# A change to a kernel

A Trainium2 kernel in raw Bass. Each change is traced through the code before it is run; then its result is given, and at the end why.

## The inputs

From the reference program:

~~~python
D_MODEL = 1024
BATCH = 1
SEQ = 256
DEPTH = 2
DEC_BATCH = 8
DEC_SEQ = 4
PAST_LEN = 256
PAGE_SIZE = 128
HEAD_DIM = 64
N_HEADS_A = D_MODEL // HEAD_DIM
MOBA_BLOCK = 256
MOBA_TOPK = 3
MOBA_QCHUNK = 128
DIL_GROUPS = ((128, 1), (512, 4), (2048, 16))
N_GROUPS_B = len(DIL_GROUPS)
N_HEADS_B = D_MODEL // (2 * HEAD_DIM)
W_MAX = max(w for w, _ in DIL_GROUPS)
ROT_DIM = HEAD_DIM // 4
ROPE_THETA = 500000.0
ATTN_SCALE = HEAD_DIM ** -0.5
D_FF = 2816
N_EXPERTS = 8
TOP_K = 2
D_FF_EXPERT = 3584
MOE_BLOCK = 128
N_A_LAYERS = DEPTH // 2
N_B_LAYERS = DEPTH - N_A_LAYERS
N_DENSE = (DEPTH + 1) // 2
N_MOE = DEPTH // 2
RMS_EPS = 1e-6
kernel_name = 'yoco_moba_dilated_moe_step'
~~~

The reference program's inputs, by name, type and shape:

~~~text
x_prompt: float32 [1, 256, 1024]
x_sample: float32 [8, 4, 1024]
cache_a_k: float32 [1, 20, 128, 16, 64]
cache_a_v: float32 [1, 20, 128, 16, 64]
cache_b_k: float32 [8, 256, 8, 64]
cache_b_v: float32 [8, 256, 8, 64]
page_table: int32 [8, 2]
norm_attn_a: float32 [1, 1024]
w_qkv_a: float32 [1, 1024, 3072]
qnorm_a: float32 [1, 64]
knorm_a: float32 [1, 64]
w_o_a: float32 [1, 1024, 1024]
norm_kv_b: float32 [1024]
w_kv_b: float32 [1024, 1024]
knorm_b: float32 [64]
norm_attn_b: float32 [1, 1024]
w_q_b: float32 [1, 1024, 1536]
qnorm_b: float32 [1, 64]
w_o_b: float32 [1, 512, 1024]
norm_ffn: float32 [2, 1024]
w_gu_dense: float32 [1, 1024, 5632]
w_down_dense: float32 [1, 2816, 1024]
w_router: float32 [1, 1024, 8]
w_gu_moe: float32 [1, 8, 1024, 7168]
w_down_moe: float32 [1, 8, 3584, 1024]
~~~

## The kernel

This version passes the check below. Parts that the changes do not touch are left out, as marked.

~~~python
import concourse.bass as bass
from concourse import mybir
from contextlib import ExitStack
F32 = mybir.dt.float32
F32R = mybir.dt.float32r
I32 = mybir.dt.int32
ALU = mybir.AluOpType
ACT = mybir.ActivationFunctionType
AXX = mybir.AxisListType.X
AXXY = mybir.AxisListType.XY
P = 128
D = 1024
KD = D // P
SEQ = 256
NSEQ, QLEN = 8, 4
NSAMP = NSEQ * QLEN
T = SEQ + NSAMP
PAST = 256
# ... lines 19 to 21 left out
HA, HB, GB = 16, 8, 3
# ... lines 23 to 55 left out
MASK_A = 384 + 2 * NSAMP
REGION = 98176
MASK_B = GB * 384 + 2 * GB * T
NBLK = NE + OVER
P_, S_ = "p", "s"
UNITS_A = [(P_, 0), (S_, 0), (P_, 1), (S_, 1), (P_, 2), (S_, 2), (P_, 3), (P_, 4), (P_, 5), (S_, 3), (P_, 6), (P_, 7)]
UNITS_B = [(P_, 0), (S_, 0), (P_, 1), (S_, 1), (P_, 2), (P_, 3)]
def unit_jobs(units):
    jobs, of = [], []
    for kind, i in units:
        of.append(list(range(len(jobs), len(jobs) + (2 if kind == P_ else 1))))
        jobs += [(kind, 2 * i), (kind, 2 * i + 1)] if kind == P_ else [(kind, i)]
    return jobs, of
def build_program(nc, io):
    ctx = ExitStack()
    with ctx:
# ... lines 72 to 74 left out
        def sem(name):
            if name not in named:
                named[name] = ctx.enter_context(nc.semaphore(name))
            return named[name]
# ... lines 79 to 87 left out
        def at(name, off, shape, dt=F32):
# ... lines 89 to 110 left out
        def attention(tag, nh, ng, nmask, off):
            b = dict(tag=tag, nh=nh, ng=ng, nj=nh // 2, nq=ng * nh // 2, w=nh * DH)
            b["units"], b["ps"] = off["units"], off["ps"]
            b["jobs"], b["of"] = unit_jobs(off["units"])
            b["qT"] = at(f"qT_{tag}", off["q"], [P, b["nq"], T])
            b["ohi"] = at(f"ohi_{tag}", off["q"], [P, b["nj"], T], F32R)
            b["olo"] = at(f"olo_{tag}", off["k"], [P, b["nj"], T], F32R)
            b["kT"] = at(f"kT_{tag}", off["k"], [P, b["nj"], T])
# ... lines 119 to 122 left out
            b["keys"] = [in_raw(o, 4 * T, 4) if r else at(f"keys{i}_{tag}", o, [P, 4, T])[:, :, :] for i, (r, o) in enumerate(off["keys"])]
            b["keys_after"] = [(o + 4 * 4 * T - 1) // (4 * PIECE) if r else None for r, o in off["keys"]]
            b["vraw_after"] = [(o + 4 * 1024 - 1) // (4 * PIECE) if r else None for r, o in off["vraw"]]
            b["kring"], b["vring"] = len(b["keys"]), len(b["vraw"])
            b["qrow"] = b["nj"] * 32
            b["qblk"] = at(f"qblk_{tag}", off["qblk"], [P, ng * 4 * b["qrow"] + 32])
            b["p"] = at(f"p_{tag}", off["p"], [P, b["ps"], ng, 384])
# ... lines 130 to 135 left out
        KS, VS, RS = 4 * 4 * T, 4 * 1024, 4 * PIECE
        A = attention("a", HA, 1, MASK_A, dict(
            q=0, k=9216, v=18432, p=49152, pt=2, st=55296, vT=58368, qblk=58368, pvs=62592, spt=64640, mask=96384, ps=4, units=UNITS_A,
            keys=[(False, 67712), (False, 67712 + KS), (True, 2 * RS), (True, 2 * RS + KS), (True, 2 * RS + 2 * KS)] + [(False, 30720 + KS * i) for i in range(4)],
            vraw=[(False, 80000 + VS * i) for i in range(4)] + [(True, 4 * RS + VS * i) for i in range(4)]))
        B = attention("b", HB, GB, MASK_B, dict(
            q=0, k=13824, v=18432, pt=0, pvs=27648, p=49152, vT=62976, st=29696, qblk=78848, spt=85120, mask=86656, ps=4, units=UNITS_B,
            keys=[(True, 2 * RS + KS * i) for i in range(4)] + [(False, 30720 + KS * i) for i in range(4)],
            vraw=[(True, 2 * RS + 4 * KS + VS * i) for i in range(3)] + [(False, 67584 + VS * i) for i in range(2)]))
        A["rs"], B["rs"] = at("rs_a", 76928, [P, 2, T]), rs
        A["z0"], B["z0"] = 0, 2 * (A["nj"] // 4)
        A["group_landed"], B["group_landed"] = 128, 256
        A["pieces"], A["nrot"], A["nv"] = 0, 16, 8
        B["pieces"], B["nrot"], B["nv"] = QKV_P + WO_P + GU_P + DN_P, 16, 4
        A["score_banks"], A["pt_banks"], A["pv_banks"], A["s_bank"] = (0, 1, 7, 5), (2,), (3, 4), 6
        B["score_banks"], B["pt_banks"], B["pv_banks"], B["s_bank"] = (0, 1, 2, 5, 7), (3,), (4,), 6
        V_BANKS = (4, 6)
        def score_unit(b, k, g):
            t = next(i for i, js in enumerate(b["of"]) if k in js)
            first, n = b["of"][t][0], len(b["of"][t])
            return b["ng"] * first + n * g + k - first
        def score_bank(b, k, g):
            return b["score_banks"][score_unit(b, k, g) % len(b["score_banks"])]
        def masked_place(b, unit):
            return next(b["ng"] * k + g + 1 for k in range(len(b["jobs"])) for g in range(b["ng"]) if score_unit(b, k, g) == unit)
        def pt_bank(b, k):
            return ps[b["pt_banks"][k % len(b["pt_banks"])]]
        def pv_out(b, j):
            return ps[b["pv_banks"][j % len(b["pv_banks"])]][:, 0:SEQ]
# ... lines 165 to 168 left out
        def job_at(b, k):
            return b["jobs"][k] if 0 <= k < len(b["jobs"]) else ("", 0)
        def exped_count(b, k):
            return sum(2 if kind == P_ else 1 for kind, _ in b["jobs"][:k + 1])
        def scored_count(b, k):
            return b["ng"] * (k + 1)
        def sample_scored(b, z):
            return scored_count(b, b["jobs"].index((S_, z)))
        A["dest"] = [A["qT"][:, i] for i in range(8)] + [A["kT"][:, i] for i in range(8)]
        B["dest"] = [B["kT"][:, i] for i in range(4)] + [B["qT"][:, i] for i in range(12)]
# ... lines 179 to 231 left out
        hi_ready, pieces_split, pieces_used = sem("hi_ready"), sem("pieces_split"), sem("pieces_used")
# ... lines 233 to 235 left out
        def load_piece(eng, p, src):
            if p >= RAW:
                eng.wait_ge(pieces_split, p - RAW + 1)
# ... lines 239 to 242 left out
                eng.wait_ge(pieces_used, p - SPL + 1)
            nc.scalar.activation(whi[:, p % SPL, 0:size], raw[:, p % RAW, 0:size], ACT.Copy).then_inc(hi_ready, 1)
        def split_lo(eng, p, size):
            eng.wait_ge(hi_ready, p + 1)
            nc.vector.tensor_tensor(wlo[:, p % SPL, 0:size], raw[:, p % RAW, 0:size],
                                    whi[:, p % SPL, 0:size].bitcast(F32), ALU.subtract).then_inc(pieces_split, 1)
        def three(out, lh, ll, rh, rl, start, stop):
            nc.tensor.matmul(out, lh, rh, start=start, stop=False)
            nc.tensor.matmul(out, lh, rl, start=False, stop=False)
            return nc.tensor.matmul(out, ll, rh, start=False, stop=stop)
        def tile_sem(tiles, m):
            return pieces_used if m % tiles[1] == tiles[1] - 1 else tile_done
        def tile_count(tiles, m):
            p0, per, tiles0 = tiles
            if m % per == per - 1:
                return p0 + m // per + 1
            return tiles0 + (m // per) * (per - 1) + m % per + 1
        G0, F0 = CONST["g_attn_a"][0], CONST["featsum"][0]
        NORMS = dict(norm_a=0, norm_f=1, norm_b=2, norm_b2=3)
        NORM_BANK = dict(norm_a=7, norm_f=3, norm_b=7)
        def norm_count(tag, k):
            return KD * NORMS[tag] + k + 1
        P_WO = QKV_P
        P_GU = P_WO + WO_P
        P_DN = P_GU + GU_P
        P_WOB = PRE - WOB_P
        tiles_a = (0, 2, 0)
        tiles_wo = (P_WO, 2, 12)
        tiles_gu = (P_GU, 2, 16)
        tiles_b = (B["pieces"], 2, 38)
        tiles_wob = (P_WOB, 4, 48)
        block = ctx.enter_context(nc.Block())
        def gain(name, k):
            a, _ = CONST[name]
            return cst[:, a + k:a + k + 1]
        def last_piece(b, i):
            end = b["pieces"] + (b["nrot"] + b["nv"]) // 2 + 2
            return max(p for p in range(end) if p % RAW == i)
        def key_load(eng, b, n):
            tg, slot = b["tag"], n % b["kring"]
            z, groups = n // 4, b["nj"] // 4
            seq, lo = 4 * (z // groups) + n % 4, 512 * (z % groups)
            loaded = sem(f"keys_loaded{z}")
            if n >= b["kring"]:
                eng.wait_ge(sem(f"scored_{tg}"), sample_scored(b, (n - b["kring"]) // 4))
            elif b["keys_after"][slot] is not None:
                eng.wait_ge(pieces_split, last_piece(b, b["keys_after"][slot]) + 1)
            if b is A:
                for j in range(2):
                    pg = eng.value_load(pgt[0:1, 2 * seq + j:2 * seq + j + 1], min_val=0, max_val=NPHYS - 1)
                    eng.dma_start(b["keys"][slot][:, :, P * j:P * j + P],
# ... lines 294 to 299 stand in the diff
            eng.dma_start(xT[:, :, :], io["xT"]).then_inc(sem("x_loaded"), 16)
            eng.dma_start(cst[:, F0:F0 + P], io["const"][:, F0:F0 + P]).then_inc(sem("sum_loaded"), 16)
            for p in range(2):
                load_piece(eng, p, W[p])
            for lo, hi in ((0, F0), (F0 + P, G0)):
                eng.dma_start(cst[:, lo:hi], io["const"][:, lo:hi]).then_inc(sem("const_loaded"), 16)
            for p in range(2, RAW):
                load_piece(eng, p, W[p])
            eng.dma_start(A["mask"][:, :], io["mask_a"]).then_inc(sem("mask_loaded_a"), 16)
            eng.wait_ge(sem("pages_loaded"), 16)
            for n in range(2):
                key_load(eng, A, n)
            for p in range(RAW, P_WO + 2):
                load_piece(eng, p, W[p])
            for n in range(2, 5):
                key_load(eng, A, n)
            eng.wait_ge(sem("normed_a"), A["nrot"] + A["nv"])
            for n in range(5, 2 * A["nj"]):
                key_load(eng, A, n)
            eng.wait_ge(sem("scored_a"), sample_scored(A, A["nj"] // 2 - 1))
            for p in range(P_WO + 2, P_WO + WO_P):
                load_piece(eng, p, W[p])
            eng.wait_ge(sem("spv_done_a"), 2 * A["nj"])
            for p in range(P_WO + WO_P, PRE):
                load_piece(eng, p, W[p])
                if p == P_DN:
                    eng.wait_ge(sem("zeros_ready"), 1)
                    eng.dma_start(o_rows[NBLK], zeros[:, :, :]).then_inc(sem("out_stored"), 16)
            def expert_piece(e, q):
                lo, hi = P * EXP_AT[q], P * EXP_AT[q + 1]
                return io["w_moe"][bass.ds(e, 1), lo:hi].rearrange("e (p n) -> p e n", p=P)
            def expert_load(n, q, e):
                slot, size = q % RING, EXP_SIZE[q % PER]
                eng.dma_start(wexp[:, slot:slot + 1, 0:size], expert_piece(e, q % PER)).then_inc(exp_loaded[slot], 16)
            for q in range(2):
                eng.wait_ge(pieces_split, PRE - RAW + q + 1)
                expert_load(0, q, 0)
            for n in range(4):
                key_load(eng, B, n)
            eng.wait_ge(sem("normed_b"), B["nrot"] + B["nv"])
            for n in range(4, 2 * B["nj"]):
                key_load(eng, B, n)
            eng.wait_ge(sem("scored_b"), sample_scored(B, 0))
            eng.wait_ge(sem("spv_done_b"), 2 * B["nj"])
            for q in range(2, RING):
                if q < RAW:
                    eng.wait_ge(pieces_split, PRE - RAW + q + 1)
                else:
                    eng.wait_ge(pieces_used, PRE - SPL + (q - RAW) % SPL + 1 if q < RAW + SPL else PRE)
                expert_load(0, q, 0)
# ... lines 350 to 385 left out
        def _(eng):
# ... lines 387 to 394 left out
            def store_keys(b, out):
                k0 = 8 if b is A else 0
                for half in range(2):
                    lo, hi = b["nj"] // 2 * half, b["nj"] // 2 * (half + 1)
                    eng.wait_ge(sem(f"finished_{b['tag']}"), k0 + hi)
                    eng.dma_start(out[P * lo:P * hi, :].rearrange("(j p) t -> p j t", p=P), b["kT"][:, lo:hi, :])\
                        .then_inc(sem(f"k_stored_{b['tag']}"), 16)
            def clear_queries(b):
                nc.gpsimd.memset(b["qblk"][:, :], 0.0).then_inc(sem(f"qblk_{b['tag']}"), 1)
            def store_values(b, out):
                eng.wait_ge(sem(f"vtok_done_{b['tag']}"), b["nj"])
                eng.dma_start(out[0:SEQ, :].rearrange("(b p) n -> p b n", p=P), b["vtok"][:, 0:2, :]).then_inc(sem(f"v_stored_{b['tag']}"), 16)
                eng.dma_start(out[SEQ:T, :], b["vtok"][0:NSAMP, 2, :]).then_inc(sem(f"v_stored_{b['tag']}"), 16)
            def value_load(b, n):
                tg, slot = b["tag"], n % b["vring"]
                z, groups = n // 4, b["nj"] // 4
                seq, lo = 4 * (z // groups) + n % 4, 512 * (z % groups)
                loaded = sem(f"vraw_loaded{z}")
                if n >= b["vring"]:
                    eng.wait_ge(sem(f"spv_done_{tg}"), n - b["vring"] + 1)
                elif b["vraw_after"][slot] is not None:
                    eng.wait_ge(pieces_split, last_piece(b, b["vraw_after"][slot]) + 1)
                if b is A:
                    for j in range(2):
                        pg = eng.value_load(pgt[0:1, 2 * seq + j:2 * seq + j + 1], min_val=0, max_val=NPHYS - 1)
                        eng.dma_start(b["vraw"][slot][:, j, :], io["cache_a_v"][0][bass.ds(pg, 1), :, lo:lo + 512]
                                      .rearrange("a p n -> p (a n)")).then_inc(loaded, 16)
                else:
                    eng.dma_start(b["vraw"][slot], io["cache_b_v"][seq].rearrange("(j p) n -> p j n", p=P)).then_inc(loaded, 32)
            eng.wait_ge(sem("const_loaded"), 32)
            for r in range(A["nrot"]):
                cosine(A, r)
                if 8 <= r < 12:
                    value_load(A, r - 8)
            for n in range(4, A["vring"]):
                value_load(A, n)
            store_keys(A, io["ak"])
            eng.wait_ge(sem("vtok_turned_a"), 4)
            clear_queries(A)
            for n in range(A["vring"], 2 * A["nj"]):
                value_load(A, n)
            store_values(A, io["av"])
            def norm_add(tag, before):
                for k in range(1, KD):
                    if k == 1:
                        eng.wait_ge(sem("norm_squared"), norm_count(tag, 0) - KD // 2)
                    else:
                        eng.wait_ge(sem("norm_added"), before + k - 1)
                    eng.wait_ge(sem("norm_squared"), norm_count(tag, k) - KD // 2)
                    nc.gpsimd.tensor_tensor(sq[:, 0], sq[:, 0], sq[:, k], ALU.add).then_inc(sem("norm_added"), 1)
            eng.dma_start(rw[:, :, :], io["w_router"][0].rearrange("(k p) e -> p k e", p=P)).then_inc(sem("router_loaded"), 16)
            norm_add("norm_f", 0)
            nc.gpsimd.memset(zeros[:, :, :], 0.0).then_inc(sem("zeros_ready"), 1)
            eng.wait_ge(sem("zeros_ready"), 1)
            for i in range(NBLK):
                eng.dma_start(h_rows[i], zeros[:, :, :]).then_inc(sem("cleared"), 16)
            for i in range(NE, NBLK):
                eng.dma_start(o_rows[i], zeros[:, :, :]).then_inc(sem("cleared"), 16)
            norm_add("norm_b", KD - 1)
            eng.wait_ge(sem("added_dn"), KD)
            eng.wait_ge(sem("out_stored"), 16)
            eng.wait_ge(sem("cleared"), 16 * (NBLK + OVER))
            eng.dma_start(B["mask"][:, :], io["mask_b"]).then_inc(sem("mask_loaded_b"), 16)
            for r in range(B["nrot"]):
                cosine(B, r)
                if r == 12:
                    store_keys(B, io["bk"])
            eng.wait_ge(sem("normed_b"), B["nrot"])
# ... lines 463 to 468 stand in the diff
                eng.wait_ge(sem("exped_b"), exped_count(B, k))
                for g in range(1, GB):
                    if g >= 2:
                        eng.wait_ge(sem("group_step"), (GB - 2) * k + g - 1)
# ... lines 473 to 479 stand in the diff
                        value_load(B, n)
            store_values(B, io["bv"])
            for k in range(1, KD):
                if k == 1:
                    eng.wait_ge(sem("row_squared"), 1)
                else:
                    eng.wait_ge(sem("row_added"), k - 1)
                eng.wait_ge(sem("row_squared"), k + 1)
                nc.gpsimd.tensor_tensor(sq[:, 0], sq[:, 0], sq[:, k], ALU.add).then_inc(sem("row_added"), 1)
            eng.wait_ge(sem("rows_ready"), 6)
            eng.wait_ge(sem("route_ready"), 2)
            for c in range(3):
                w = TB[c][1]
                for i in range(2):
                    for j in range(4):
                        nc.gpsimd.indirect_dma_start(h_parts, bass.IndirectOffsetOnAxis(ap=rowi[0:w, i, c, j:j + 1], axis=0),
                                                     htok[0:w, c, 256 * j:256 * j + 256], None).then_inc(sem("rows_moved"), 16)
            eng.wait_ge(sem("rows_moved"), 384)
            eng.wait_ge(sem("last_stored"), 16)
            for i in range(2):
                for c, (t0, w) in enumerate(TB):
                    for j in range(4):
                        nc.gpsimd.indirect_dma_start(mixed[i][0:w, c, 256 * j:256 * j + 256], None, o_parts,
                                                     bass.IndirectOffsetOnAxis(ap=rowi[0:w, 2 + i, c, j:j + 1], axis=0)).then_inc(sem("rows_moved"), 16)
            for b in "ab":
                eng.wait_ge(sem(f"k_stored_{b}"), 32)
                eng.wait_ge(sem(f"v_stored_{b}"), 32)
        @block.tensor
        def _(eng):
            eng.wait_ge(sem("sum_loaded"), 16)
            def take(p):
                eng.wait_ge(pieces_split, p + 1)
            def norm_sum(tag, k):
                if k < KD // 2:
                    eng.wait_ge(sem("norm_squared"), k + 1)
                else:
                    eng.wait_ge(sem("x_squared"), k - KD // 2 + 1)
                ins = nc.tensor.matmul(ps[7][:, 0:T], con("featsum"), sq[:, k], start=k == 0, stop=k == KD - 1)
                if k == KD - 1:
                    ins.then_inc(sem("norm_summed"), 1)
            def norm_total(tag, added):
                eng.wait_ge(sem("norm_added"), added)
                nc.tensor.matmul(ps[NORM_BANK[tag]][:, 0:T], con("featsum"), sq[:, 0], start=True, stop=True).then_inc(sem("norm_summed"), 1)
            def first_tile():
                eng.wait_ge(hi_ready, 1)
                for k in range(KD):
                    eng.wait_ge(sem("norm_lo_ready"), norm_count("norm_a", k))
                    nc.tensor.matmul(ps[0][:, 0:T], whi[:, 0, 2 * k * P:2 * k * P + P], hh[:, k], start=k == 0, stop=False)
                    nc.tensor.matmul(ps[0][:, 0:T], whi[:, 0, 2 * k * P:2 * k * P + P], hl[:, k], start=False, stop=False)
                take(0)
# ... lines 530 to 533 left out
            def project(b, tiles, sources):
                nrot, nt = b["nrot"], b["nrot"] + b["nv"]
                fresh = set()
                for m in range(nt + 2):
                    if m == 0 and b is A:
                        first_tile()
                        fresh.add("norm_a")
                    elif m < nt:
                        if m % 2 == 0:
                            take(b["pieces"] + m // 2)
                        if m >= 4:
                            eng.wait_ge(sem(f"normed_{b['tag']}"), m - 3)
                        elif b is B:
                            eng.wait_ge(sem("added_dn"), m + 5)
                        name, xh, xl = sources(m)
                        piece = b["pieces"] + m // 2
# ... lines 550 to 557 left out
                        if m == 0 and b is B:
                            norm_total("norm_b", 2 * KD - 2)
                    if m % 4 == 0 and 1 <= m // 4 <= nrot // 4:
# ... lines 561 to 567 left out
                    if 0 <= m - 2 < nrot:
# ... lines 569 to 574 left out
                    if m % 2 == 1 and 0 <= m - 7 < nrot:
                        r = m - 7
                        eng.wait_ge(sem(f"head_factor_{b['tag']}"), r // 4 + 1)
                        if r >= 2:
                            eng.wait_ge(sem(f"finished_{b['tag']}"), r)
# ... lines 580 to 583 left out
                    if nrot + 2 <= m < nt:
                        turn_values(b, m - nrot - 2)
            def turn_values(b, v):
                tg = b["tag"]
                eng.wait_ge(sem(f"normed_{tg}"), b["nrot"] + v + 1)
                if v < 2:
                    eng.wait_ge(sem(f"rooted_{tg}"), 4)
                    eng.wait_ge(sem(f"rotated_{tg}"), b["nrot"])
# ... lines 592 to 596 left out
            def attend(b):
                tg, nj, ng = b["tag"], b["nj"], b["ng"]
                nt = b["nrot"] + b["nv"]
                out_bank = ps[b["s_bank"]]
                def bank_free(k, g):
                    u, ring = score_unit(b, k, g), len(b["score_banks"])
                    if u < ring:
# ... lines 604 to 606 left out
                        else:
                            eng.wait_ge(sem(f"finished_{tg}"), b["nrot"])
                    elif ng == 1:
# ... lines 610 to 612 left out
                def pair_scores(ks, j):
                    eng.wait_ge(sem(f"finished_{tg}"), b["nrot"] - nj + j + 1)
                    for g in range(ng):
                        for i in range(2):
                            bank_free(ks[i], g)
                        for q0, n in ((0, P), (P, 2 * P)):
                            for i in range(2):
                                r, q = slice(64 * i, 64 * i + 64), b["qT"][64 * i:64 * i + 64, g * nj + j, :]
                                ins = nc.tensor.matmul(ps[score_bank(b, ks[i], g)][:, q0:q0 + n], q[:, q0:q0 + P], b["kT"][r, j, 0:n],
                                                       start=True, stop=True)
                                if q0 == P:
                                    ins.then_inc(sem(f"scored_{tg}"), 1)
                def sample_scores(k, z):
                    eng.wait_ge(sem(f"keys_loaded{z}"), b["group_landed"])
                    eng.wait_ge(sem(f"new_keys_{tg}"), z + 1)
                    eng.wait_ge(sem(f"qblk_{tg}"), z // (nj // 4) + 2)
                    for g in range(ng):
                        bank_free(k, g)
                        for s in range(4):
                            for c in range(4):
                                at_ = (4 * g + s) * b["qrow"] + 32 * (4 * z % nj + c)
                                ins = nc.tensor.matmul(ps[score_bank(b, k, g)][32 * c:32 * c + 32, 0:T], b["qblk"][:, at_:at_ + 32],
                                                       b["keys"][(4 * z + s) % b["kring"]][:, c, :], start=s == 0, stop=s == 3)
                        ins.then_inc(sem(f"scored_{tg}"), 1)
                def turn_probs(k, kind):
                    if ng == 1:
                        eng.wait_ge(sem(f"probs_{tg}"), k + 1)
                    else:
                        kinds = [x for x, _ in b["jobs"][:k + 1]]
                        if kind == S_:
                            eng.wait_ge(sem(f"sample_groups_added_{tg}"), kinds.count(kind))
                        eng.wait_ge(sem(f"sample_probs_{tg}" if kind == S_ else f"probs_{tg}"), kinds.count(kind))
# ... lines 645 to 690 left out
                def pick_rows(z):
                    eng.wait_ge(sem("so_scaled"), b["z0"] + z + 1)
# ... lines 693 to 697 left out
                n, lag = len(b["units"]), 1 if ng == 1 else 2
                turn_values(b, nj - 2)
                if ng > 1:
                    turn_values(b, nj - 1)
                for t in range(n + lag + 2):
# ... lines 703 to 705 left out
                    elif kind == S_:
                        sample_scores(jobs_of(b, t)[0], i)
                    if t == 0 and ng == 1:
                        turn_values(b, nj - 1)
                    if t == n and ng == 1:
# ... lines 711 to 717 left out
                    elif kind2 == S_:
                        sample_values(jobs_of(b, t - lag - 1)[0], i2)
                    kind3, i3 = unit_at(b, t - lag - 2)
                    if kind3 == S_:
# ... lines 722 to 732 left out
            def residual(p0, tiles, tag, b, early=False):
                kn, xh, xl, tg = b["nj"], b["ohi"], b["olo"], b["tag"]
                per, groups = tiles[1], kn // 4
                first = 4 * (groups - 1)
                for m in range(2) if early else range(KD):
                    if early:
                        eng.wait_ge(sem(f"exped_{tg}"), exped_count(b, max(k for k in range(len(b["jobs"])) if score_bank(b, k, 0) == m)))
# ... lines 740 to 744 left out
                    for k in range(first) if early else range(first if m < 2 else 0, kn):
                        if m == 0:
                            eng.wait_ge(sem(f"o_low_{tg}"), k + 1)
                            eng.wait_ge(sem(f"so_copied_{tg}"), groups + k // 4 + 1)
# ... lines 749 to 757 left out
            project(A, tiles_a, lambda m: ("norm_a", hh, hl))
            attend(A)
            residual(P_WO, tiles_wo, "wo", A)
# ... lines 761 to 801 left out
            project(B, tiles_b, lambda m: ("norm_b2", hh2, hl2) if 4 <= m < 16 else ("norm_b", hh, hl))
            attend(B)
            residual(P_WOB, tiles_wob, "wob", B)
# ... lines 805 to 944 left out
        def _(eng):
# ... lines 946 to 963 left out
            def project(b, gains):
                nrot, nt, tg = b["nrot"], b["nrot"] + b["nv"], b["tag"]
                for m in range(nt):
                    if m % 2 == 0:
                        split_upto(b["pieces"] + m // 2 + 2)
                    if m < nrot:
# ... lines 970 to 977 left out
                    if m >= nrot + 3:
                        copy_values(b, m - nrot - 3)
# ... lines 980 to 993 left out
            def attend(b):
                tg, nj, ng = b["tag"], b["nj"], b["ng"]
# ... lines 996 to 1006 left out
                def exp(k, kind, u):
                    if k >= b["ps"] and ng == 1:
# ... lines 1009 to 1011 left out
                    src = psum[:, s0:s0 + 1, :] if ng == 1 else p
# ... lines 1013 to 1031 left out
                def sample_high(z):
                    eng.wait_ge(sem("picked"), b["z0"] + z + 1)
                    t0, j0 = SEQ + 16 * (z // (nj // 4)), 4 * z % nj
                    nc.scalar.activation(b["ohi"][:, j0:j0 + 4, t0:t0 + 16].rearrange("p j (s q) -> p j s q", q=QLEN),
                                         ps[b["s_bank"]][:, 0:64].rearrange("p (s j q) -> p j s q", s=4, j=4), ACT.Copy).then_inc(sem("so_high"), 1)
                def output_high(j):
                    eng.wait_ge(sem(f"pv_done_{tg}"), 2 * j + 2)
                    nc.scalar.activation(b["ohi"][:, j, 0:SEQ], pv_out(b, j), ACT.Copy).then_inc(sem(f"o_copied_{tg}"), 1)
                def exp_job(k):
                    exp(k, *b["jobs"][k])
                def copy_job(k):
                    copy_probs(k, *b["jobs"][k])
                def output(t):
# ... lines 1045 to 1047 left out
                    elif kind == S_:
# ... lines 1049 to 1051 left out
                if ng > 1:
                    copy_values(b, nj - 1)
                for t in range(len(b["units"]) + 5):
                    now = jobs_of(b, t)
                    kind4, i4 = unit_at(b, t - 4)
                    if ng == 1:
                        if kind4 == S_:
# ... lines 1059 to 1071 left out
                    else:
                        prompts = [k for k in jobs_of(b, t - 1) if b["jobs"][k][0] == P_]
                        before = jobs_of(b, t - 2)
                        for k in prompts[0:1]:
                            normalise(k, b["jobs"][k][1])
                        for k in before[0:1]:
                            copy_job(k)
                        if kind4 == S_:
# ... lines 1080 to 1085 left out
                        for k in prompts[1:2]:
                            normalise(k, b["jobs"][k][1])
# ... lines 1088 to 1099 left out
            project(A, lambda r: qs[:, 0:1] if r < 8 else gain("kn_a", 0))
            attend(A)
# ... lines 1102 to 1128 left out
            project(B, lambda r: gain("kn_b", 0) if r < 4 else qs[:, 1:2])
            attend(B)
# ... lines 1131 to 1198 left out
        @block.vector
        def _(eng):
            eng.wait_ge(sem("gains_loaded"), 16)
            done = [0]
            def split_upto(p):
                while done[0] <= min(p, PRE - 1):
                    src = W[done[0]]
                    split_lo(eng, done[0], src.shape[1] * src.shape[2])
                    done[0] += 1
            steps = [0]
            def chain(ins):
                steps[0] += 1
                ins.then_inc(sem("vector_step"), 1)
                eng.wait_ge(sem("vector_step"), steps[0])
            V = nc.vector
            def norm_gain(tag, name, k):
                V.tensor_scalar(hn[:, k], xT[:, k], gain(name, k), None, ALU.mult).then_inc(sem("norm_gained"), 1)
            def norm_lo(tag, k, xh, xl):
                eng.wait_ge(sem("norm_hi_ready"), norm_count(tag, k))
                V.tensor_tensor(xl[:, k], hn[:, k], xh[:, k].bitcast(F32), ALU.subtract).then_inc(sem("norm_lo_ready"), 1)
            def norm_factor(tag, dst):
                eng.wait_ge(sem("norm_root"), NORMS[tag] + 1)
                chain(V.reciprocal(dst[:, 0], rt[:, 0]))
            def project(b, tiles):
                nrot, nt, tg = b["nrot"], b["nrot"] + b["nv"], b["tag"]
                for m in range(nt + 3):
                    if m < nt:
                        if m % 2 == 0:
                            split_upto(b["pieces"] + m // 2 + 2)
                        dst = b["dest"][m] if m < nrot else b["vT"][:, m - nrot]
                        eng.wait_ge(tile_sem(tiles, m), tile_count(tiles, m))
                        V.tensor_tensor(dst, ps[m % 4][:, 0:T], b["rs"][:, 0], ALU.mult).then_inc(sem(f"normed_{tg}"), 1)
                    if 0 <= m - 2 < nrot:
                        r = m - 2
                        eng.wait_ge(sem(f"turned_{tg}"), r + 1)
                        chain(V.tensor_tensor(sq[:, 7], ps[6][:, 0:T], con("sin"), ALU.mult))
                        eng.wait_ge(sem(f"cosine_{tg}"), r + 1)
                        V.tensor_tensor(b["dest"][r], b["dest"][r], sq[:, 7], ALU.add).then_inc(sem(f"rotated_{tg}"), 1)
                        eng.wait_ge(sem(f"rotated_{tg}"), r + 1)
                    if m % 4 == 1 and 1 <= m // 4 <= 4:
                        g = m // 4 - 1
                        eng.wait_ge(sem(f"rooted_{tg}"), g + 1)
                        if g >= 1:
                            eng.wait_ge(sem(f"spread_{tg}"), 4 * g)
                        V.reciprocal(b["rs"][:, 1], rt[:, 1]).then_inc(sem(f"head_factor_{tg}"), 1)
                    if 0 <= m - 7 < nrot:
                        r = m - 7
                        eng.wait_ge(sem(f"spread_{tg}"), r + 1)
                        V.tensor_tensor(b["dest"][r], b["dest"][r], ps[(5, 7)[r % 2]][:, 0:T], ALU.mult).then_inc(sem(f"finished_{tg}"), 1)
            def attend(b):
# ... lines 1249 to 1274 stand in the diff
                        eng.wait_ge(sem(f"pt_turned_{tg}"), k - b["ps"] + 1)
                    for g in range(ng):
                        eng.wait_ge(sem(f"scored_{tg}"), score_unit(b, k, g) + 1)
                        for i, (lo, hi) in enumerate(((0, P), (P, 384))):
                            at_ = ps[score_bank(b, k, g)][:, lo:hi]
                            out = at_ if ng == 1 else b["p"][:, k % b["ps"], g, lo:hi]
                            ins = V.tensor_tensor_reduce(out=out, in0=at_, in1=b["mask"][:, 384 * g + lo:384 * g + hi], scale=1.0,
                                                         scalar=-3.0e38, op0=ALU.add, op1=ALU.max, accum_out=st[:, ng * i + g:ng * i + g + 1])
                        ins.then_inc(sem(f"masked_{tg}"), 1)
                    eng.wait_ge(sem(f"masked_{tg}"), scored_count(b, k))
                    V.tensor_reduce(st[:, 8:10], st[:, 0:2 * ng].rearrange("p (a g) -> p a g", g=ng), AXX, ALU.max, negate=True)                        .then_inc(sem(f"maxed_{tg}"), 1)
                def probabilities(k, u):
                    st = b["st"][:, u % 4]
                    eng.wait_ge(sem(f"exped_{tg}"), exped_count(b, k))
                    ins = V.reciprocal(st[:, 16:18], st[:, 12:14])
                    if ng > 1:
                        ins.then_inc(sem(f"totals_{tg}"), 1)
                        return
                    chain(ins)
                    p = b["p"][:, k % b["ps"]]
                    V.tensor_scalar(p[:, 0, 0:P], p[:, 0, 0:P], st[:, 16:17], None, ALU.mult)
                    V.tensor_scalar(p[:, 0, P:384], p[:, 0, P:384], st[:, 17:18], None, ALU.mult).then_inc(sem(f"probs_{tg}"), 1)
                def sample_max(k, z):
                    st, gr = b["sst"][:, z % 2], z // groups
                    if ng == 1:
                        eng.wait_ge(sem(f"scored_{tg}"), score_unit(b, k, 0) + 1)
                        bank = ps[score_bank(b, k, 0)]
                        V.tensor_tensor(bank[:, PAST:T], bank[:, PAST:T], b["mask"][:, 384 + NSAMP * gr:384 + NSAMP * (gr + 1)], ALU.add)\
                            .then_inc(sem(f"masked_{tg}"), 1)
                        eng.wait_ge(sem(f"masked_{tg}"), scored_count(b, k))
                        V.tensor_reduce(st[:, 4:5], bank[:, 0:T], AXX, ALU.max, negate=True).then_inc(sem(f"smaxed_{tg}"), 1)
                    else:
                        if k >= b["ps"]:
                            eng.wait_ge(sem(f"pt_turned_{tg}"), k - b["ps"] + 1)
                        for g in range(ng):
                            eng.wait_ge(sem(f"scored_{tg}"), score_unit(b, k, g) + 1)
                            at_ = ps[score_bank(b, k, g)][:, 0:T]
                            m0 = 384 * ng + T * (ng * gr + g)
                            V.tensor_tensor_reduce(out=b["p"][:, k % b["ps"], g, 0:T], in0=at_, in1=b["mask"][:, m0:m0 + T], scale=1.0, scalar=-3.0e38,
                                                   op0=ALU.add, op1=ALU.max, accum_out=st[:, g:g + 1]).then_inc(sem(f"masked_{tg}"), 1)
                        eng.wait_ge(sem(f"masked_{tg}"), scored_count(b, k))
                        V.tensor_reduce(st[:, 4:5], st[:, 0:ng], AXX, ALU.max, negate=True).then_inc(sem(f"smaxed_{tg}"), 1)
                def sample_probs(k, z):
                    st = b["sst"][:, z % 2]
                    eng.wait_ge(sem(f"exped_{tg}"), exped_count(b, k))
                    V.reciprocal(st[:, 8:9], st[:, 6:7]).then_inc(sem(f"sample_probs_{tg}" if ng > 1 else f"probs_{tg}"), 1)
                def sample_low(z):
                    eng.wait_ge(sem("so_high"), b["z0"] + z + 1)
                    t0, j0 = SEQ + 16 * (z // groups), 4 * z % nj
                    high = b["ohi"][:, j0:j0 + 4, t0:t0 + 16].bitcast(F32).rearrange("p j (s q) -> p j s q", q=QLEN)
                    V.tensor_tensor(b["olo"][:, j0:j0 + 4, t0:t0 + 16].rearrange("p j (s q) -> p j s q", q=QLEN),
                                    ps[b["s_bank"]][:, 0:64].rearrange("p (s j q) -> p j s q", s=4, j=4), high, ALU.subtract)\
                        .then_inc(sem(f"so_copied_{tg}"), 1)
                def prompt_low(j):
                    eng.wait_ge(sem(f"o_copied_{tg}"), j + 1)
                    if j == 0:
                        eng.wait_ge(sem(f"k_stored_{tg}"), 32)
                    V.tensor_tensor(b["olo"][:, j, 0:SEQ], pv_out(b, j), b["ohi"][:, j, 0:SEQ].bitcast(F32), ALU.subtract)\
                        .then_inc(sem(f"o_low_{tg}"), 1)
                def max_job(k):
                    kind, u = b["jobs"][k]
                    (masked_max if kind == P_ else sample_max)(k, u)
                def probs_job(k):
                    kind, u = b["jobs"][k]
                    if kind == P_:
# ... lines 1340 to 1352 stand in the diff
                    kind4, i4 = unit_at(b, t - 4)
                    if ng == 1:
                        for k in before[1:2]:
                            probs_job(k)
                        if kind4 == S_:
                            sample_low(i4)
                        for k in now:
                            max_job(k)
                        if low[0] == P_:
                            prompt_low(low[1])
                        for k in now[0:1]:
                            probs_job(k)
                    else:
                        for k in now[0:1]:
                            max_job(k)
                        for k in before:
                            probs_job(k)
                        for k in now[1:2]:
                            max_job(k)
                        if low[0] == P_:
                            prompt_low(low[1])
                        if kind4 == S_:
                            sample_low(i4)
                eng.wait_ge(sem(f"v_stored_{tg}"), 32)
            def add_tile(m, tag):
                V.tensor_tensor(xT[:, m], xT[:, m], ps[m % 4][:, 0:T], ALU.add).then_inc(sem(f"added_{tag}"), 1)
                eng.wait_ge(sem(f"added_{tag}"), m + 1)
            V.tensor_scalar(qs[:, 0:1], gain("qn_a", 0), SCALE, None, ALU.mult)
            V.tensor_scalar(qs[:, 1:2], gain("qn_b", 0), SCALE, None, ALU.mult).then_inc(sem("q_gains"), 1)
            eng.wait_ge(sem("x_loaded"), 16)
            for k in range(KD):
                norm_gain("norm_a", "g_attn_a", k)
            for k in range(KD):
                norm_lo("norm_a", k, hh, hl)
            split_upto(0)
            norm_factor("norm_a", A["rs"])
            split_upto(1)
            eng.wait_ge(sem("const_loaded"), 32)
            project(A, tiles_a)
            attend(A)
            for m in range(KD):
                eng.wait_ge(tile_sem(tiles_wo, m), tile_count(tiles_wo, m))
                add_tile(m, "wo")
                norm_gain("norm_f", "g_ffn0", m)
                if m % 2 == 0:
                    if m > 0:
                        norm_lo("norm_f", m - 1, hh, hl)
                    split_upto(P_WO + m // 2 + 2)
                    norm_lo("norm_f", m, hh, hl)
            norm_lo("norm_f", KD - 1, hh, hl)
# ... lines 1403 to 1434 left out
            norm_factor("norm_b", B["rs"])
# ... lines 1436 to 1440 left out
            project(B, tiles_b)
            attend(B)
# ... lines 1443 to 1618 left out
def constants():
# ... lines 1620 to 1634 left out
    pos = np.concatenate([np.arange(SEQ), np.tile(PAST + np.arange(QLEN), NSEQ)]).astype(np.float32)
# ... lines 1636 to 1658 left out
def masks():
    import numpy as np
    i = np.arange(P)
    def prompt(ok):
        t = np.arange(SEQ)
        m = ok(t[:, None], t[None, :])
        return np.concatenate([m[0:P, 0:P], m[P:, :]], axis=1)
    def sample(ok, gr):
        pos = PAST + (i % QLEN)[:, None]
        new = np.arange(NSAMP)[None, :]
        own = new // QLEN == 4 * gr + (i[:, None] // 8) % 4
        return ok(pos, np.arange(PAST)[None, :]), own & ok(pos, PAST + new % QLEN)
# ... lines 1671 to 1673 left out
    for gr in range(2):
        ma[:, 384 + NSAMP * gr:384 + NSAMP * (gr + 1)] = sample(causal, gr)[1]
    mb = np.zeros((P, MASK_B), bool)
    for g, (win, dil) in enumerate(((128, 1), (512, 4), (2048, 16))):
        ok = lambda q, k: (k <= q) & (q - k <= win) & ((q - k) % dil == 0)
        mb[:, 384 * g:384 * (g + 1)] = prompt(ok)
        for gr in range(2):
            lo = 384 * GB + T * (GB * gr + g)
            mb[:, lo:lo + T] = np.concatenate(sample(ok, gr), axis=1)
    return tuple(np.where(m, 0.0, NEG).astype(np.float32) for m in (ma, mb))
# ... lines 1684 to 1691 left out
    at = np.cumsum([0] + DN_CHUNKS)
    parts += [chunks[:, at[i]:at[i + 1]].transpose(0, 2, 1, 3) for i in range(EXP_DN)]
    return np.concatenate([a.reshape(NE, -1) for a in parts], axis=1)
def kernel(x_prompt, x_sample, cache_a_k, cache_a_v, cache_b_k, cache_b_v, page_table,
# ... lines 1696 to 1702 left out
    x = np.concatenate([np.asarray(x_prompt).reshape(SEQ, D), np.asarray(x_sample).reshape(NSAMP, D)], axis=0)
# ... lines 1704 to 1712 left out
    arrays = dict(
        xT=np.ascontiguousarray(x.reshape(T, KD, P).transpose(2, 1, 0)), const=const, mask_a=mask_a, mask_b=mask_b,
        cache_a_k=np.asarray(cache_a_k).reshape(NPHYS, PAGE, HA * DH).transpose(0, 2, 1), cache_a_v=np.asarray(cache_a_v).reshape(1, NPHYS, PAGE, HA * DH),
        cache_b_k=np.asarray(cache_b_k).reshape(NSEQ, PAST, HB * DH).transpose(0, 2, 1), cache_b_v=np.asarray(cache_b_v).reshape(NSEQ, PAST, HB * DH),
# ... lines 1717 to 1727 left out
    return (y[:SEQ].reshape(1, SEQ, D), y[SEQ:].reshape(NSEQ, QLEN, D),
            ak[:SEQ].reshape(1, 1, SEQ, HA, DH), av[:SEQ].reshape(1, 1, SEQ, HA, DH),
            bk[:SEQ].reshape(1, SEQ, HB, DH), bv[:SEQ].reshape(1, SEQ, HB, DH),
            ak[SEQ:].reshape(1, NSEQ, QLEN, HA, DH), av[SEQ:].reshape(1, NSEQ, QLEN, HA, DH),
            bk[SEQ:].reshape(NSEQ, QLEN, HB, DH), bv[SEQ:].reshape(NSEQ, QLEN, HB, DH))
~~~

## The check

Each version is built for the chip and then run in the instruction-level simulator with its race detector on. The run must end, and the outputs must be finite and agree with the reference within bounds. A version can fail by a data race, a semaphore race, a deadlock, NaN or inf, wrong values, a read of memory that it has not written, or a refusal by the build. The simulator fills memory that was never written with NaN and refuses most reads of bytes that still belong to an earlier tile.

## Change 1, to the kernel above

~~~diff
--- before.py
+++ after.py
@@ -294,6 +294,28 @@
                                   io["cache_a_k"][bass.ds(pg, 1), lo:lo + 512, :].rearrange("a (c p) n -> p (a c) n", p=P)).then_inc(loaded, 16)
             else:
                 eng.dma_start(b["keys"][slot][:, :, 0:PAST], io["cache_b_k"][seq].rearrange("(c p) n -> p c n", p=P)).then_inc(loaded, 32)
+        def new_keys(eng, copy, b, z):
+            tg, nj = b["tag"], b["nj"]
+            if z >= 1:
+                eng.wait_ge(sem(f"scored_{tg}"), sample_scored(b, z - 1))
+            for i in range(4):
+                ins = copy(b["keys"][(4 * z + i) % b["kring"]][:, :, PAST:T], b["kT"][:, 4 * z % nj:4 * z % nj + 4, SEQ:T])
+            ins.then_inc(sem(f"new_keys_{tg}"), 1)
+        def query_block(eng, copy, b, gr):
+            tg, nj, ng, groups = b["tag"], b["nj"], b["ng"], b["nj"] // 4
+            if gr == 0:
+                eng.wait_ge(sem(f"qblk_{tg}"), 1)
+                eng.wait_ge(sem(f"finished_{tg}"), b["nrot"])
+            else:
+                eng.wait_ge(sem(f"scored_{tg}"), sample_scored(b, groups - 1))
+            for g in range(ng):
+                for r in range(2):
+                    n, step = 4 * b["qrow"], b["qrow"] + 8
+                    blk = b["qblk"][64 * r:64 * r + 64, g * n:g * n + n + 32].rearrange("p (s x) -> p s x", x=step)[:, :, 0:b["qrow"]]
+                    ins = copy(blk.rearrange("p s (j c) -> p s j c", c=32)[:, :, :, QLEN * r:QLEN * r + QLEN],
+                                        b["qT"][64 * r:64 * r + 64, g * nj:(g + 1) * nj, SEQ + 16 * gr:SEQ + 16 * gr + 16]
+                                        .rearrange("p j (s q) -> p s j q", q=QLEN))
+            ins.then_inc(sem(f"qblk_{tg}"), 1)
         @block.sync
         def _(eng):
             eng.dma_start(cst[:, G0:NCONST], io["const"][:, G0:NCONST]).then_inc(sem("gains_loaded"), 16)
@@ -463,6 +485,11 @@
             clear_queries(B)
             for n in (3, 4, 0, 1, 2):
                 value_load(B, n)
+            query_block(eng, nc.gpsimd.tensor_copy, B, 0)
+            eng.wait_ge(sem("qblk_b"), 2)
+            eng.wait_ge(pieces_split, B["pieces"] + (B["nrot"] + B["nv"]) // 2 + 2)
+            new_keys(eng, nc.gpsimd.tensor_copy, B, 0)
+            eng.wait_ge(sem("new_keys_b"), 1)
             def add_groups(k):
                 kind, u = B["jobs"][k]
                 p, w, tg = B["p"][:, k % B["ps"]], 384 if kind == P_ else T, "groups_added_b" if kind == P_ else "sample_groups_added_b"
@@ -473,7 +500,13 @@
                     ins = nc.gpsimd.tensor_tensor(p[:, 0, 0:w], p[:, 0, 0:w], p[:, g, 0:w], ALU.add)
                     ins.then_inc(sem("group_step" if g < GB - 1 else tg), 1)
             z1 = B["jobs"].index((S_, 1))
+            z0 = B["jobs"].index((S_, 0))
             for k in range(len(B["jobs"])):
+                if k == z0:
+                    new_keys(eng, nc.gpsimd.tensor_copy, B, 1)
+                    eng.wait_ge(sem("new_keys_b"), 2)
+                    query_block(eng, nc.gpsimd.tensor_copy, B, 1)
+                    eng.wait_ge(sem("qblk_b"), 3)
                 add_groups(k)
                 if k == z1 + 1:
                     for n in range(B["vring"], 2 * B["nj"]):
@@ -1249,26 +1282,6 @@
                 tg, nj, ng = b["tag"], b["nj"], b["ng"]
                 groups = nj // 4
                 eng.wait_ge(sem(f"mask_loaded_{tg}"), 16)
-                def new_keys(z):
-                    if z >= 1:
-                        eng.wait_ge(sem(f"scored_{tg}"), sample_scored(b, z - 1))
-                    for i in range(4):
-                        ins = V.tensor_copy(b["keys"][(4 * z + i) % b["kring"]][:, :, PAST:T], b["kT"][:, 4 * z % nj:4 * z % nj + 4, SEQ:T])
-                    ins.then_inc(sem(f"new_keys_{tg}"), 1)
-                def query_block(gr):
-                    if gr == 0:
-                        eng.wait_ge(sem(f"qblk_{tg}"), 1)
-                        eng.wait_ge(sem(f"finished_{tg}"), b["nrot"])
-                    else:
-                        eng.wait_ge(sem(f"scored_{tg}"), sample_scored(b, groups - 1))
-                    for g in range(ng):
-                        for r in range(2):
-                            n, step = 4 * b["qrow"], b["qrow"] + 8
-                            blk = b["qblk"][64 * r:64 * r + 64, g * n:g * n + n + 32].rearrange("p (s x) -> p s x", x=step)[:, :, 0:b["qrow"]]
-                            ins = V.tensor_copy(blk.rearrange("p s (j c) -> p s j c", c=32)[:, :, :, QLEN * r:QLEN * r + QLEN],
-                                                b["qT"][64 * r:64 * r + 64, g * nj:(g + 1) * nj, SEQ + 16 * gr:SEQ + 16 * gr + 16]
-                                                .rearrange("p j (s q) -> p s j q", q=QLEN))
-                    ins.then_inc(sem(f"qblk_{tg}"), 1)
                 def masked_max(k, u):
                     st = b["st"][:, u % 4]
                     if ng > 1 and k >= b["ps"]:
@@ -1340,13 +1353,14 @@
                         probabilities(k, u)
                     else:
                         sample_probs(k, u)
-                        if u + 1 < 2 * groups:
-                            new_keys(u + 1)
-                        if u == groups - 1:
-                            query_block(1)
-                query_block(0)
-                eng.wait_ge(pieces_split, b["pieces"] + (b["nrot"] + b["nv"]) // 2 + 2)
-                new_keys(0)
+                        if u + 1 < 2 * groups and b is A:
+                            new_keys(eng, V.tensor_copy, b, u + 1)
+                        if u == groups - 1 and b is A:
+                            query_block(eng, V.tensor_copy, b, 1)
+                if b is A:
+                    query_block(eng, V.tensor_copy, b, 0)
+                    eng.wait_ge(pieces_split, b["pieces"] + (b["nrot"] + b["nv"]) // 2 + 2)
+                    new_keys(eng, V.tensor_copy, b, 0)
                 for t in range(len(b["units"]) + 5):
                     now, before = jobs_of(b, t), jobs_of(b, t - 1)
                     low = unit_at(b, t - (3 if ng == 1 else 4))
~~~

### Trace

1. The diff, hunk by hunk.
- Hunk 1: `new_keys` and `query_block` become shared helpers taking `eng`, `copy`, `b`. They touch `keys`, `kT`, `qblk`, `qT`, and semaphores `new_keys_*`, `qblk_*`, `scored_*`, `finished_*`.
- Hunk 2: GpSimd, after B's first value loads, runs `query_block(B, 0)`, a wait on `qblk_b` 2, a `pieces_split` wait, `new_keys(B, 0)` and a wait on `new_keys_b` 1.
- Hunk 3: the `add_groups` loop runs `new_keys(B, 1)` and `query_block(B, 1)` at `k == z0`, each followed by a wait.
- Hunk 4: the two local functions leave VectorE's `attend`.
- Hunk 5: VectorE makes these calls for A only.

2. Numbers for B. nj=4, ng=3, groups=1, nrot=16, nv=4, key ring 8, `ps`=4. UNITS_B gives jobs 0 P0, 1 P1, 2 S0, 3 P2, 4 P3, 5 S1, 6 to 9 P4..P7. So z0=2, z1=5, `sample_scored(B, 0)` = 3*(2+1) = 9.

3. Does A change? The calls pass `V.tensor_copy` and `eng` in the same places with the same waits. `groups = nj // 4` stays in VectorE's `attend`, and the helpers compute their own. A is the same stream.

4. Operand legality on GpSimd. `qT`, `kT`, `qblk` and `keys` are all SBUF and no PSUM is touched. For `query_block`: qrow=128, n=512, step=136, and the slice of 544 splits into 4 rows of 136, cut to 128. The output view is 64 partitions by 4 by 4 by 4 and the input has the same shape. `qblk` holds 3*512+32=1568, and g=2 ends at 1024+544=1568. `new_keys` is 128 by 4 by 32 on both sides. Partition starts are 0 and 64. Legal and in bounds.

5. Semaphore values. `qblk_b`: memset gives 1, block 0 gives 2, block 1 gives 3, all on GpSimd, with `eng.wait_ge(sem(f"qblk_{tg}"), 1)` before the first copies. TensorE waits for z+2: 2, then 3. `new_keys_b`: 1, then 2, and TensorE waits z+1. No second engine increments either one.

6. Only the last of six copies (g=2, r=1, partitions 64 to 127) increments `qblk_b`. Could partitions 0 to 63 of an earlier copy be pending? The Trainium skill's GPSIMD page says completion needs all eight cores, idle cores still send a dummy request, and the tensor-engine page calls each Q7 strictly FIFO. Cores 0 to 3 therefore take their earlier shares before answering the last copy. The same holds for the four copies of `new_keys`, each over all 128 partitions. The memset before them is covered by an explicit wait, and no copy reads what a preceding one wrote.

7. Can GpSimd be late enough to deadlock at the start? Its value loads n=0..2 wait on `pieces_split` up to at most pieces+12. `split_upto(pieces + 9 + 2)` in VectorE's B project raises it to that value, and nothing in that project waits for these copies. `finished_b` 16 also comes from project. TensorE scores unit 0 (six `scored_b` increments) needing no `new_keys_b`, then blocks in job 2 until GpSimd gives `qblk_b` 2 and `new_keys_b` 1. No cycle.

8. Does the `k == z0` wait close a cycle? Before it GpSimd does `add_groups(0)` and `(1)`, needing `exped_b` for jobs 0 and 1. Then it needs `scored_b` 9. TensorE at t=1 scores job 2 as units 6 to 8, over a ring of five banks, so it needs earlier units masked; VectorE masks jobs 0 and 1 in p slots 0 and 1 with no `pt_turned` wait. The lag is 2, so no turning of probabilities comes before t=1's scores. Value 9 arrives. At t=3, S1 needs `new_keys_b` 2 and `qblk_b` 3; at t=2 TensorE needs probabilities of jobs 0 and 1, whose group sums GpSimd has already issued. `add_groups(2)` comes after the copies but their wait is already satisfied by 9. The unprinted `bank_free` lines are not followed.

9. Memory reuse: `olo_b` lies on `kT_b` (both `off["k"]`). `sample_low(0)` on VectorE writes `olo[:, 0:4, 256:272]`, while `new_keys(B, 1)` reads `kT[:, 0:4, 256:288]`. Formerly both were on VectorE, in program order. Does anything order them now? `sample_low(0)` waits `so_high`, which follows `picked`, which TensorE raises after sample values of S0, which follow `turn_probs(2, S_)`. That waits `sample_groups_added_b` 1, raised by `add_groups(2)`. GpSimd issues `add_groups(2)` only after `eng.wait_ge(sem("new_keys_b"), 2)`. The read has completed before the overwrite.

10. The same question for `ohi_b` on `qT_b`. `query_block(B, 1)` reads tokens 272 to 287. `sample_high(0)` writes 256 to 271, disjoint; `sample_high(1)` writes 272 to 287 only after S1's scores, which waited for `qblk_b` 3. Prompt outputs write 0 to 255. Block 0's reads precede `qblk_b` 2 and so S0's scores.

11. Write targets. `new_keys(B, 1)` fills slots 4 to 7 (region bytes 30720 to 49151), columns 256 to 287; the cache DMA fills 0 to 255. The earlier user of those bytes is guarded for the DMA by `normed_b` 20. `scored_b` 9 implies it too, since `turn_values(b, 3)` waits `normed_b` 16+3+1=20 ahead of the scores. Slots 0 to 3 are in the raw ring and keep the `pieces_split` wait. `query_block(B, 1)` overwrites columns TensorE read for S0, finished at 9.

12. Waits VectorE loses in B: `qblk_b`, `finished_b` 16, `pieces_split`, `scored_b` 9. Its first instructions now are `masked_max` writes to `p` and `st`. p slot 3 is bytes 62976 to 67583, on `vT_b`; the write waits for job 3's scores, issued after all `turn_values`. `sample_max(2)` waits its own `scored_b` values. `mask_loaded_b` remains. Nothing else leaned on the removed waits in the printed lines.

13. Forecast: no fault was found. The riskiest new access is the GpSimd read of `kT` tokens 256 to 271 against VectorE's `sample_low(0)`, and `eng.wait_ge(sem("new_keys_b"), 2)` ahead of `add_groups(2)` closes it. The remaining doubt is in left-out lines such as `bank_free`. The version should pass.

Verdict before the run: it passes the check (chance of passing: 85 in 100).

### Result

The version passed the check. It also gave the right result on a Trainium2 chip.

## Why change 1 passed

A near version failed with a data race:

~~~text
RaceCondition: Serialization hazard (Pool instruction with Q7 core 0 reading SBUF partitions 64-79 then Pool instruction with Q7 core 4 reading SBUF partitions 64-79): the earlier instruction is Pool instruction #128 and engine Pool is only synchronized with Pool instructions through #117 when the current instruction issues; two Q7 cores both reading, or both writing, the same 16 SBUF partitions at the same time can corrupt data and hang the Pool engine (seen on trn2 hardware). Make the Pool engine wait for the earlier instruction's completion before it issues the current one.
Earlier instruction:
[cut]
~~~

From that version to this one:

~~~diff
--- before.py
+++ after.py
@@ -487,5 +487,8 @@
                 value_load(B, n)
             query_block(eng, nc.gpsimd.tensor_copy, B, 0)
+            eng.wait_ge(sem("qblk_b"), 2)
+            eng.wait_ge(pieces_split, B["pieces"] + (B["nrot"] + B["nv"]) // 2 + 2)
             new_keys(eng, nc.gpsimd.tensor_copy, B, 0)
+            eng.wait_ge(sem("new_keys_b"), 1)
             def add_groups(k):
                 kind, u = B["jobs"][k]
@@ -502,5 +505,7 @@
                 if k == z0:
                     new_keys(eng, nc.gpsimd.tensor_copy, B, 1)
+                    eng.wait_ge(sem("new_keys_b"), 2)
                     query_block(eng, nc.gpsimd.tensor_copy, B, 1)
+                    eng.wait_ge(sem("qblk_b"), 3)
                 add_groups(k)
                 if k == z1 + 1:
~~~

The weakest place is the passage between GpSimd instructions whose operands start at different partitions. In `query_block`, the `r=1` copies start at partition 64, so core 0 handles 64-79. The `new_keys` copies start at 0 over 128 partitions, so core 4 handles 64-79. Both read there. The near version ran the two back to back. Its message reports exactly this: core 0, then core 4, both reading 64-79, with Pool synchronized only through #117. The pair is likely the last `r=1` copy of `query_block(B, 0)` and a copy of `new_keys(B, 0)`.

The added `eng.wait_ge(sem("qblk_b"), 2)` holds the second until all six copies are complete. The same change of start recurs at `k == z0`: `new_keys(B, 1)` to `query_block(B, 1)`, then to `add_groups(2)`. The waits on `new_keys_b` 2 and `qblk_b` 3 separate them; a version lacking only those was not run.

The deciding rule, that two cores must not both read or both write the same 16 partitions at once, comes from the message. The GPSIMD skill page adds that consecutive Pool instructions are no barrier between cores. Before the change these copies were `V.tensor_copy` on VectorE, where no Q7 cores take part. The simulator's race detector accepted the passing version, and separately the chip gave the right result.

The trace in hindsight. The forecast was right. Step 6 carried the Pool ordering argument, but tested only late completion and stale data between copies; it never asked whether two cores could read the same 16 partitions. That hazard is what the added waits close, so the pass was reached without its main reason. Step 1 listed these waits, and step 9 used `new_keys_b` 2 for a different, sound purpose: ordering the `kT` read before `sample_low(0)`. Steps 8 and 9 rested partly on left-out lines (`bank_free`, the sample values and `picked`). The pass settles, for the runs made, the doubt in step 13 about a deadlock through `bank_free`.

To carry over. When copies move to GpSimd, compare the start partitions of each Pool instruction with those of the earlier ones, not only the one just before it: where different Q7 cores would read, or write, the same 16 partitions, look for a wait or an explicit drain that covers the earlier one's completion, even if no data passes between them.
